# A change to a kernel

A Trainium2 kernel in Tile. Each change is traced through the code before it is run; then its result is given, and at the end why.

## The inputs

From the reference program:

~~~python
D_MODEL = 1024
BATCH = 1
SEQ = 512
DEPTH = 1
CONV_DIM = 512
CONV_WIDTH = 3
N_HEADS = 16
N_KV_HEADS = 4
HEAD_DIM = 64
GROUP = N_HEADS // N_KV_HEADS
CMP_LEN = 32
CMP_STRIDE = 16
CMP_HIDDEN = 256
SEL_LEN = 64
SEL_TOP = 16
WINDOW = 512
Q_BLOCK = 64
N_NSA_BRANCHES = 3
D_FF = -(-8 * D_MODEL // (3 * 256)) * 256
EPS = 1e-6
Q_COLS = N_HEADS * HEAD_DIM
KV_COLS = N_KV_HEADS * HEAD_DIM
IN_SIZES = (CONV_DIM, CONV_DIM, CONV_DIM, Q_COLS,
            KV_COLS, KV_COLS, KV_COLS, KV_COLS, KV_COLS, KV_COLS,
            N_NSA_BRANCHES * N_HEADS, D_MODEL, D_MODEL)
IN_COLS = sum(IN_SIZES)
kernel_name = "hybrid_shortconv_nsa_gated_merge"
_drawn_inputs = setup_inputs
def setup_inputs(seed: int = 0) -> dict:
    key = jax.random.key(seed)
    ks = jax.random.split(key, 20)
    L = DEPTH
    nrm = lambda k, shape, fan_in: jax.random.normal(k, shape, jnp.float32) * (fan_in ** -0.5)
    gain = lambda k, shape: 1.0 + 0.05 * jax.random.normal(k, shape, jnp.float32)
    return {
        "x": jax.random.normal(ks[0], (BATCH, SEQ, D_MODEL), jnp.float32),
        "w_in": nrm(ks[1], (L, D_MODEL, IN_COLS), D_MODEL),
        "conv_w": nrm(ks[2], (L, CONV_WIDTH, CONV_DIM), CONV_WIDTH),
        "w_conv_out": nrm(ks[3], (L, CONV_DIM, D_MODEL), CONV_DIM),
        "cmp_pos_k": 0.1 * jax.random.normal(ks[4], (L, CMP_LEN, HEAD_DIM), jnp.float32),
        "cmp_w1_k": nrm(ks[5], (L, CMP_LEN * HEAD_DIM, CMP_HIDDEN), CMP_LEN * HEAD_DIM),
        "cmp_w2_k": nrm(ks[6], (L, CMP_HIDDEN, HEAD_DIM), CMP_HIDDEN),
        "cmp_pos_v": 0.1 * jax.random.normal(ks[7], (L, CMP_LEN, HEAD_DIM), jnp.float32),
        "cmp_w1_v": nrm(ks[8], (L, CMP_LEN * HEAD_DIM, CMP_HIDDEN), CMP_LEN * HEAD_DIM),
        "cmp_w2_v": nrm(ks[9], (L, CMP_HIDDEN, HEAD_DIM), CMP_HIDDEN),
        "w_attn_out": nrm(ks[10], (L, Q_COLS, D_MODEL), Q_COLS),
        "w_o": nrm(ks[11], (L, D_MODEL, D_MODEL), D_MODEL),
        "g_mix": gain(ks[12], (L, D_MODEL)),
        "g_ffn": gain(ks[13], (L, D_MODEL)),
        "w_gate": nrm(ks[14], (L, D_MODEL, D_FF), D_MODEL),
        "w_up": nrm(ks[15], (L, D_MODEL, D_FF), D_MODEL),
        "w_down": nrm(ks[16], (L, D_FF, D_MODEL), D_FF),
        "g_final": gain(ks[17], (D_MODEL,)),
    }
def setup_inputs(seed=0):
    import zlib
    import numpy as np
    out = dict(_drawn_inputs(seed))
    spreads = {}
    factors = {'cmp_pos_k': 32.685, 'cmp_pos_v': 3.527}
    for name, (base, spread) in spreads.items():
        noise = np.random.default_rng([zlib.crc32(name.encode()), seed]).standard_normal(out[name].shape)
        drawn = base * np.exp(spread * noise) if base else spread * noise
        out[name] = __import__('jax').numpy.asarray(drawn.astype(out[name].dtype))
    for name, factor in factors.items():
        out[name] = (out[name] * factor).astype(out[name].dtype)
    return out
~~~

## The kernel

This version passes the check below. Lines that stand in the diff are not repeated here, as marked.

~~~python
from contextlib import ExitStack
import concourse.bass as bass
import concourse.tile as tile
from concourse import mybir
from concourse.masks import make_identity
F32 = mybir.dt.float32
F32R = mybir.dt.float32r
AF = mybir.ActivationFunctionType
ALU = mybir.AluOpType
PSUM = bass.MemoryType.PSUM
P = 128
S = 512
D = 1024
KD = D // P
NT = S // P
HD = 64
HEADS = 16
KVH = 4
NB = 32
L2 = 16
FT = 22
EPS = 1e-6
NEG = -1.0e30
GELU_C = 0.7978845608028654
GELU_A = 0.044715
def f(ap):
    return ap.bitcast(F32)
def body(tc, a):
    nc = tc.nc
    es = ExitStack()
    def pool(stack, **kw):
        return stack.enter_context(tc.tile_pool(**kw))
    base = pool(es, name="base", bufs=1, side="left")
    wp = pool(es, name="wp", bufs=3, side="left")
    def const(shape, name):
        return base.tile(shape, F32, name=name)
    gmix = const([P, KD], "gmix")
    convw = const([P, 4, 3], "convw")
    posd = [const([P, 2, L2], "posk"), const([P, 2, L2], "posv")]
    ident = const([P, P], "ident")
    tri = const([P, NT, P], "tri")
    cmsk = const([P, NT, NB], "cmsk")
# ... lines 43 to 61 stand in the diff
    def wchunk(src, n, eng=None):
        return split(load(src, n), n, eng)
    def mm3(ps, wh, wl, xh, xl, first, last):
        nc.tensor.matmul(ps, wh, xh, start=first, stop=False)
        nc.tensor.matmul(ps, wh, xl, start=False, stop=False)
        nc.tensor.matmul(ps, wl, xh, start=False, stop=last)
    def denseA(ps, w, xh, xl, nk=KD, off=0, cols=slice(0, S)):
        wh, wl = w
        for k in range(nk):
            c = slice(off + k * P, off + (k + 1) * P)
            mm3(ps, wh[:, c], wl[:, c], xh[:, k, cols], xl[:, k, cols],
                k == 0, k == nk - 1)
# ... lines 74 to 128 stand in the diff
    nc.gpsimd.memset(cmsk, 0.0)
    nc.gpsimd.affine_select(out=cmsk, in_=cmsk, pattern=[[P, NT], [-16, NB]],
                            compare_op=ALU.is_ge, fill=NEG, base=-31, channel_multiplier=1)
    blkH = [None, None]
    blkL = [None, None]
    def build_blocks(v):
        blk = ep.tile([P, L2, KVH, NB], F32, name="blk")
        nc.gpsimd.memset(blk[:, :, :, NB - 1:NB], 0.0)
        for ct in range(2):
            kc = ep.tile([P, S], F32, name="kc", bufs=2)
            nc.vector.tensor_tensor(kc, pc[2 * v + ct], rstdb, op=ALU.mult)
            for hp in range(2):
                rows = slice(hp * HD, (hp + 1) * HD)
                for lp in range(2):
                    s0 = kc[rows, lp:lp + 1]
                    src = bass.AP(tensor=s0.tensor, offset=s0.offset,
                                  ap=[s0.ap[0], [2, L2], [16, NB - 1]])
                    pos = posd[v][rows, lp, :].unsqueeze(2).to_broadcast([HD, L2, NB - 1])
                    nc.vector.tensor_tensor(
                        blk[lp * HD:(lp + 1) * HD, :, 2 * ct + hp, 0:NB - 1],
                        src, pos, op=ALU.add)
        bh = ep.tile([P, L2, KVH * NB], F32R, name="bh")
        bl = ep.tile([P, L2, KVH * NB], F32R, name="bl")
        bv = blk.rearrange("p l h n -> p l (h n)")
        nc.scalar.activation(bh, bv, AF.Copy)
        nc.vector.tensor_tensor(bl, bv, f(bh), op=ALU.subtract)
        blkH[v], blkL[v] = bh, bl
    hid = [None, None]
    def hidden(v, q):
        if q == 0:
            hid[v] = eps.tile([P, S], F32, name="acc")
        wh, wl = wchunk(a["w1"][v, q], 1024)
        for l in range(4):
            l2 = 4 * q + l
            c = slice(l * 256, (l + 1) * 256)
            o = hid[v][:, 0:256]
            bh, bl = blkH[v][:, l2], blkL[v][:, l2]
            nc.tensor.matmul(o, bh, wh[:, c], start=(l2 == 0), stop=False)
            nc.tensor.matmul(o, bh, wl[:, c], start=False, stop=False)
            nc.tensor.matmul(o, bl, wh[:, c], start=False, stop=(l2 == L2 - 1))
    def gelu_T(v):
        x = hid[v][:, 0:256]
        t = ep.tile([P, 256], F32, name="gt")
        nc.scalar.activation(t, x, AF.Square)
        nc.vector.tensor_scalar(t, t, GELU_A, 1.0, op0=ALU.mult, op1=ALU.add)
        nc.vector.tensor_tensor(t, x, t, op=ALU.mult)
        nc.scalar.activation(t, t, AF.Tanh, scale=GELU_C)
        g = ep.tile([P, 256], F32, name="gg")
        nc.vector.scalar_tensor_tensor(g, in0=t, scalar=1.0, in1=x, op0=ALU.add, op1=ALU.mult)
        ps = eps.tile([P, S], F32, name="acc")
        for c in range(2):
            nc.tensor.transpose(ps[:, c * P:(c + 1) * P], g[:, c * P:(c + 1) * P], ident)
        gh = ep.tile([P, 256], F32R, name="gh")
        gl = ep.tile([P, 256], F32R, name="gl")
        nc.scalar.activation(gh, ps[:, 0:256], AF.Copy)
        nc.vector.tensor_tensor(gl, ps[:, 0:256], f(gh), op=ALU.subtract)
        return gh, gl
    def k_cmp():
        gh, gl = gelu_T(0)
        wh, wl = wchunk(a["w2k"], 256, nc.vector)
        ps = eps.tile([P, S], F32, name="acc")
        o = ps[:, 0:P]
        for c in range(2):
# ... lines 192 to 200 stand in the diff
        ps = eps.tile([P, S], F32, name="acc")
        o = ps[:, 0:HD]
        for c in range(2):
            cc = slice(c * P, (c + 1) * P)
            wc_ = slice(c * HD, (c + 1) * HD)
            nc.tensor.matmul(o, gh[:, cc], wh[:, wc_], start=(c == 0), stop=False)
            nc.tensor.matmul(o, gh[:, cc], wl[:, wc_], start=False, stop=False)
            nc.tensor.matmul(o, gl[:, cc], wh[:, wc_], start=False, stop=(c == 1))
        for g in range(KVH):
            src = o[g * NB:(g + 1) * NB]
# ... lines 211 to 239 stand in the diff
                    nc.tensor.matmul(o, nH[:, k, ts_], wh[:, c], start=(k == 0), stop=False)
                    nc.tensor.matmul(o, nH[:, k, ts_], wl[:, c], start=False, stop=False)
# ... lines 242 to 282 stand in the diff
        ps = psA.tile([P, S], F32, name="acc")
        denseA(ps, w, nH, nL)
        q = ap_.tile([P, 2, S], F32R, name="q")
        lo, hi = slice(0, HD), slice(HD, P)
        nc.scalar.activation(q[lo, 0], ps[lo], AF.Copy)
        nc.scalar.activation(q[hi, 1], ps[hi], AF.Copy)
        nc.vector.tensor_tensor(q[hi, 0], ps[lo], f(q[lo, 0]), op=ALU.subtract)
# ... lines 290 to 319 stand in the diff
        qs = slice(i * P, (i + 1) * P)
        w = (i + 1) * P
        ncol = NB + 2 * w
        sm = ap_.tile([P, 2, 3], F32, name="sm")
        fac = ap_.tile([P, 2, 3], F32, name="fac")
        pts = []
        for h in range(2):
            ps = psS.tile([P, 3 * S], F32, name="sc")
            b0 = S - NB - 2 * P
            pieces = [(0, 288)]
            c0 = 288
            while c0 < ncol:
                n = min(512, ncol - c0)
                pieces.append((c0, n))
# ... lines 334 to 341 stand in the diff
            sv = ps[:, S - 2 * P:S - 2 * P + 2 * w].rearrange("p (j b c) -> p b j c", b=2, c=P)
            regs = [(0, NB), (NB, w), (NB + S, w)]
            nc.vector.tensor_tensor_reduce(
                out=pt[:, 0:NB], in0=ps[:, b0:b0 + NB], in1=cmsk[:, i], scale=1.0,
                scalar=-3.0e38, op0=ALU.add, op1=ALU.max, accum_out=mx[:, 0:1])
            for b in range(2):
                r0 = regs[b + 1][0]
                nc.vector.tensor_tensor_reduce(
# ... lines 350 to 359 stand in the diff
        nc.vector.reciprocal(fac, fac)
        gv = gates[:, i].rearrange("p (b h) -> p h b", h=HEADS)[:, 2 * pr:2 * pr + 2]
        nc.vector.tensor_tensor(fac, fac, gv, op=ALU.mult)
        for h in range(2):
            for b in range(3):
                r0, n = regs[b]
                nc.vector.tensor_scalar(pts[h][:, r0:r0 + n], pts[h][:, r0:r0 + n],
                                        fac[:, h, b:b + 1], None, op0=ALU.mult)
        av = psV.tile([P, 2 * P], F32, name="av")
        tp = psT.tile([P, S], F32, name="tp")
        for h in range(2):
            nc.tensor.transpose(tp[0:NB, h * P:(h + 1) * P], pts[h][:, 0:NB], ident)
        th = ap_.tile([P, S], F32R, name="th", bufs=3)
        tl = ap_.tile([P, S], F32R, name="tl", bufs=3)
        nc.scalar.activation(th[0:NB, 0:256], tp[0:NB, 0:256], AF.Copy)
        nc.vector.tensor_tensor(tl[0:NB, 0:256], tp[0:NB, 0:256], f(th[0:NB, 0:256]),
                                op=ALU.subtract)
        nc.tensor.matmul(av, VC[:, g], th[0:NB, 0:256], start=True, stop=False)
        nc.tensor.matmul(av, VC[:, g], tl[0:NB, 0:256], start=False, stop=False)
        for j in range(i + 1):
            tp = psT.tile([P, S], F32, name="tp")
            for b in range(2):
                for h in range(2):
                    r0 = NB + b * S + j * P
                    nc.tensor.transpose(tp[:, (2 * b + h) * P:(2 * b + h + 1) * P],
                                        pts[h][:, r0:r0 + P], ident)
            th = ap_.tile([P, S], F32R, name="th", bufs=3)
            tl = ap_.tile([P, S], F32R, name="tl", bufs=3)
            nc.scalar.activation(th, tp, AF.Copy)
            nc.vector.tensor_tensor(tl, tp, f(th), op=ALU.subtract)
            for b in range(2):
                bs = slice(b * 256, (b + 1) * 256)
                nc.tensor.matmul(av, VT[:, j, b, g], th[:, bs], start=False, stop=False)
                nc.tensor.matmul(av, VT[:, j, b, g], tl[:, bs], start=False,
                                 stop=(j == i and b == 1))
        ol = ap_.tile([HD, 2 * P], F32, name="ol")
        nc.scalar.activation(ol, av[HD:P], AF.Copy)
        for h in range(2):
# ... lines 398 to 421 stand in the diff
    acc = pool(es, name="accp", bufs=8, space=PSUM, reuse_waits="tile")
    p2 = pool(pst, name="p2", bufs=1, side="left")
    mst = ExitStack()
# ... lines 425 to 468 stand in the diff
    def rms(t, nparts):
        nc.vector.tensor_reduce(st[:, t, 0:1], ssq[:, t, 0:nparts], axis=mybir.AxisListType.X,
                                op=ALU.add)
        nc.vector.tensor_scalar(st[:, t, 0:1], st[:, t, 0:1], 1.0 / D, EPS,
                                op0=ALU.mult, op1=ALU.add)
        nc.gpsimd.tensor_tensor(st[:, t, 1:2], st[:, t, 0:1], mhalf[:, 0:1], op=ALU.pow)
    def wo_evac(ps, c, t):
        cs = slice(c * 256, (c + 1) * 256)
        nc.vector.tensor_tensor(h1[:, t, cs], ps, h1[:, t, cs], op=ALU.add)
        jk = lp.tile([P, S], F32, name="jk", bufs=1)
        nc.scalar.activation(jk[:, 0:256], h1[:, t, cs], AF.Square, accum_out=ssq[:, t, c:c + 1])
    def wo_mm(ps, w, kh, t):
        wh, wl = w
        ts_ = slice(t * P, (t + 1) * P)
        for kk in range(4):
            k = 4 * kh + kk
            c = slice(kk * 256, (kk + 1) * 256)
            nc.tensor.matmul(ps, mH[:, k, ts_], wh[:, c], start=(k == 0), stop=False)
            nc.tensor.matmul(ps, mH[:, k, ts_], wl[:, c], start=False, stop=False)
            nc.tensor.matmul(ps, mL[:, k, ts_], wh[:, c], start=False, stop=(k == KD - 1))
    for c in range(4):
        ws = [wchunk(a["wo"][c, kh], 1024) for kh in range(2)]
        pss = [acc.tile([P, S], F32, name="acc") for _ in range(NT)]
        if c < 3:
            for kh in range(2):
                for t in range(NT):
                    wo_mm(pss[t][:, 0:256], ws[kh], kh, t)
            for t in range(NT):
                wo_evac(pss[t][:, 0:256], c, t)
        else:
            for t in range(NT):
                for kh in range(2):
                    wo_mm(pss[t][:, 0:256], ws[kh], kh, t)
                wo_evac(pss[t][:, 0:256], c, t)
    mst.close()
    oyst.close()
    fp = pool(es, name="fp", bufs=1, side="right")
    n2H = nH
    n2L = nL
    for t in range(NT):
        rms(t, 4)
        n2 = fp.tile([P, D], F32, name="n2", bufs=2)
        nc.vector.scalar_tensor_tensor(n2, in0=h1[:, t], scalar=st[:, t, 1:2], in1=gffn,
                                       op0=ALU.mult, op1=ALU.mult)
        for hf in range(2):
            ps = acc.tile([P, S], F32, name="acc")
            for kk in range(4):
                k = 4 * hf + kk
                nc.tensor.transpose(ps[:, kk * P:(kk + 1) * P], n2[:, k * P:(k + 1) * P], ident)
            pv = ps.rearrange("p (k c) -> p k c", c=P)
            ks_, ts_ = slice(4 * hf, 4 * hf + 4), slice(t * P, (t + 1) * P)
            nc.scalar.activation(n2H[:, ks_, ts_], pv, AF.Copy)
            nc.vector.tensor_tensor(n2L[:, ks_, ts_], pv, f(n2H[:, ks_, ts_]), op=ALU.subtract)
    aH = fp.tile([P, FT, S], F32R, name="aH")
    aL = fp.tile([P, FT, S], F32R, name="aL")
    for ft in range(FT):
        wg = wchunk(a["wg"][ft], 1024)
        wu = wchunk(a["wu"][ft], 1024)
        pg = acc.tile([P, S], F32, name="acc")
        pu = acc.tile([P, S], F32, name="acc")
        if ft == 0:
            for hf in range(2):
                cols = slice(hf * 256, (hf + 1) * 256)
                denseA(pg[:, cols], wg, n2H, n2L, cols=cols)
                denseA(pu[:, cols], wu, n2H, n2L, cols=cols)
        else:
            denseA(pg, wg, n2H, n2L)
            denseA(pu, wu, n2H, n2L)
        sg = fp.tile([P, S], F32, name="sg", bufs=2)
        nc.scalar.activation(sg, pg, AF.Silu)
        nc.vector.tensor_tensor(sg, pu, sg, op=ALU.mult)
        nc.scalar.activation(aH[:, ft], sg, AF.Copy)
        nc.vector.tensor_tensor(aL[:, ft], sg, f(aH[:, ft]), op=ALU.subtract)
    for n in range(2):
        cs = slice(n * 512, (n + 1) * 512)
        pss = [acc.tile([P, S], F32, name="acc") for _ in range(NT)]
        def wd_mm(w, fc, t):
            wh, wl = w
            ts_ = slice(t * P, (t + 1) * P)
            for ff in range(2):
                k = 2 * fc + ff
                c = slice(ff * 512, (ff + 1) * 512)
                nc.tensor.matmul(pss[t], aH[:, k, ts_], wh[:, c], start=(k == 0), stop=False)
                nc.tensor.matmul(pss[t], aH[:, k, ts_], wl[:, c], start=False, stop=False)
                nc.tensor.matmul(pss[t], aL[:, k, ts_], wh[:, c], start=False, stop=(k == FT - 1))
        for fc in range(FT // 2):
            w = wchunk(a["wd"][n, fc], 1024)
            for t in range(NT):
                wd_mm(w, fc, t)
        for t in range(NT):
            nc.vector.tensor_tensor(h1[:, t, cs], pss[t], h1[:, t, cs], op=ALU.add)
            jk = lp.tile([P, S], F32, name="jk", bufs=1)
            nc.scalar.activation(jk, h1[:, t, cs], AF.Square, accum_out=ssq[:, t, n:n + 1])
            if n == 1:
                rms(t, 2)
                nc.vector.scalar_tensor_tensor(h1[:, t], in0=h1[:, t], scalar=st[:, t, 1:2],
                                               in1=gfin, op0=ALU.mult, op1=ALU.mult)
                nc.sync.dma_start(a["out_0"][t], h1[:, t])
    es.close()
def layout(inp):
    import numpy as np
    c = np.ascontiguousarray
    w = inp["w_in"][0]
    def colblocks(m):
        k, n = m.shape
        return c(m.reshape(k // P, P, n // P, P).transpose(2, 1, 0, 3))
    x = inp["x"][0]
    o = {}
    o["x"] = c(x.reshape(NT, P, D))
    o["xT"] = c(x.T.reshape(KD, P, S))
    o["g_mix"] = c(inp["g_mix"][0].reshape(KD, P).T)
    o["conv_w"] = c(inp["conv_w"][0].reshape(3, 4, P).transpose(2, 1, 0))
    for n in "kv":
        p = inp["cmp_pos_" + n][0].reshape(L2, 2, HD).transpose(2, 1, 0)
        o["pos_" + n] = c(np.concatenate([p, p], 0))
    o["wc"] = c(w[:, 2560:3072].reshape(KD, P, 512))
# ... lines 585 to 591 stand in the diff
                           colblocks(w[:, 0:512])], 1))
    o["w1"] = c(np.stack([inp["cmp_w1_" + n][0].reshape(4, 4, P, 256).transpose(0, 2, 1, 3)
                          for n in "kv"]))
    k2 = inp["cmp_w2_k"][0].reshape(2, P, HD).transpose(1, 0, 2)
    o["w2k"] = c(np.concatenate([k2, k2], 2))
    o["w2v"] = c(inp["cmp_w2_v"][0].reshape(2, P, HD).transpose(1, 0, 2))
    o["wgc"] = colblocks(w[:, 4144:5168])
    o["wga"] = colblocks(w[:, 5168:6192])
    o["wco"] = c(colblocks(inp["w_conv_out"][0]).reshape(4, 2, P, 4 * P).transpose(0, 2, 1, 3))
    o["wao"] = colblocks(inp["w_attn_out"][0])
    o["wo"] = c(inp["w_o"][0].reshape(2, 4, P, 4, 256).transpose(3, 0, 2, 1, 4))
    o["g_ffn"] = c(inp["g_ffn"][0].reshape(1, D))
    o["g_final"] = c(inp["g_final"].reshape(1, D))
    o["wg"] = colblocks(inp["w_gate"][0])
    o["wu"] = colblocks(inp["w_up"][0])
    o["wd"] = c(inp["w_down"][0].reshape(FT // 2, 2, P, 2, 512).transpose(3, 0, 2, 1, 4))
    flat = {"wk", "wq", "wgc", "wga", "wao", "wg", "wu"}
    for n in flat:
        o[n] = o[n].reshape(o[n].shape[0], P, -1)
    o["wcv"] = o["wcv"].reshape(4, 3, P, 1024)
    o["w1"] = o["w1"].reshape(2, 4, P, 1024)
    o["w2k"] = o["w2k"].reshape(P, 256)
    o["w2v"] = o["w2v"].reshape(P, 128)
    o["wco"] = o["wco"].reshape(4, P, 1024)
    o["wo"] = o["wo"].reshape(4, 2, P, 1024)
    o["wd"] = o["wd"].reshape(2, FT // 2, P, 1024)
    return o
def kernel(**inputs):
    import numpy as np
    import concourse.bacc as bacc
    from concourse.bass_utils import run_bass_kernel_spmd
    arrays = layout({n: np.asarray(v) for n, v in inputs.items()})
    nc = bacc.Bacc("TRN2", target_bir_lowering=False, num_devices=1)
    a = {n: nc.dram_tensor(n, v.shape, mybir.dt.from_np(v.dtype), kind="ExternalInput").ap()
         for n, v in arrays.items()}
    a["out_0"] = nc.dram_tensor("out_0", (NT, P, D), F32, kind="ExternalOutput").ap()
    with tile.TileContext(nc) as tc:
        body(tc, a)
    r = run_bass_kernel_spmd(nc, [arrays], core_ids=[0])
    return r.results[0]["out_0"].reshape(1, S, D)
~~~

## The check

Each version is built for the chip and then run in the instruction-level simulator with its race detector on. The run must end, and the outputs must be finite and agree with the reference within bounds. A version can fail by a data race, a semaphore race, a deadlock, NaN or inf, wrong values, a read of memory that it has not written, or a refusal by the build. The simulator fills memory that was never written with NaN and refuses most reads of bytes that still belong to an earlier tile. Tile gives a tile its slot at its first write; tiles of one tag take their slots in the order in which the code first writes them, while other ready work may be reordered; a deadlock over slots is found when the kernel is built.

## Change 1, to the kernel above

~~~diff
--- before.py
+++ after.py
@@ -43,19 +43,24 @@
     gates = const([P, NT, 48], "gates")
     rstd = const([P, NT], "rstd")
     mhalf = const([P, NT], "mhalf")
-    gffn = const([P, D], "gffn")
-    gfin = const([P, D], "gfin")
+    rs8 = const([P, NT], "rs8")
+    nrs8 = const([P, NT], "nrs8")
+    rs2 = const([P, NT], "rs2")
+    rstdb = const([P, S], "rstdb")
+    warm = const([P, 1], "warm")
     nc.scalar.dma_start(gmix, a["g_mix"])
+    nc.vector.memset(warm, 0.0)
+    nc.scalar.activation(warm, warm, AF.Exp)
     make_identity(nc, ident)
     nc.gpsimd.memset(mhalf, -0.5)
     def load(src, n):
-        raw = wp.tile([P, 1120], F32, name="raw")
+        raw = wp.tile([P, 1024], F32, name="raw")
         nc.sync.dma_start(raw[:, :n], src)
         return raw
     def split(raw, n, eng=None):
         eng = eng or nc.gpsimd
-        h = wp.tile([P, 1120], F32R, name="wh")
-        l = wp.tile([P, 1120], F32R, name="wl")
+        h = wp.tile([P, 1024], F32R, name="wh")
+        l = wp.tile([P, 1024], F32R, name="wl")
         nc.scalar.activation(h[:, :n], raw[:, :n], AF.Copy)
         eng.tensor_tensor(l[:, :n], raw[:, :n], f(h[:, :n]), op=ALU.subtract)
         return h, l
@@ -74,55 +79,47 @@
     ntp = pool(es, name="ntp", bufs=1, side="left")
     nH = ntp.tile([P, KD, S], F32R, name="nH")
     nL = ntp.tile([P, KD, S], F32R, name="nL")
+    kvst = ExitStack()
+    kvp = pool(kvst, name="kvp", bufs=1, side="left")
+    KC = NB + 8 * P
+    KH = [kvp.tile([P, 2, KC], F32R, name="KH") for _ in range(2)]
+    KL = [kvp.tile([P, 2, KC], F32R, name="KL") for _ in range(2)]
+    VT = kvp.tile([P, NT, 2, KVH, P], F32R, name="VT")
+    VC = kvp.tile([NB, KVH, P], F32R, name="VC")
     est = ExitStack()
     ep = pool(est, name="ep", bufs=1, side="right")
     eps = pool(est, name="eps", bufs=8, space=PSUM)
-    xT = ep.tile([P, KD, S], F32, name="xT")
-    xgst = ExitStack()
-    xgp = pool(xgst, name="xgp", bufs=1, side="left")
-    xgH = xgp.tile([P, KD, S], F32R, name="xgH")
-    xgL = xgp.tile([P, KD, S], F32R, name="xgL")
+    ss = ep.tile([P, NT], F32, name="ss")
     pc = [eps.tile([P, S], F32, name="acc") for _ in range(4)]
     for k in range(KD):
-        nc.sync.dma_start(xT[:, k], a["xT"][k])
+        xT = ep.tile([P, S], F32, name="xT", bufs=4)
+        nc.sync.dma_start(xT, a["xT"][k])
         raw = load(a["wc"][k], 512)
-        nc.scalar.activation(xgH[:, k], xT[:, k], AF.Copy, scale=gmix[:, k:k + 1])
-        nc.vector.scalar_tensor_tensor(xgL[:, k], in0=xT[:, k], scalar=gmix[:, k:k + 1],
-                                       in1=f(xgH[:, k]), op0=ALU.mult, op1=ALU.subtract)
+        nc.scalar.activation(nH[:, k], xT, AF.Copy, scale=gmix[:, k:k + 1])
+        nc.vector.scalar_tensor_tensor(nL[:, k], in0=xT, scalar=gmix[:, k:k + 1],
+                                       in1=f(nH[:, k]), op0=ALU.mult, op1=ALU.subtract)
         wh, wl = split(raw, 512)
         for m in range(4):
             c = slice(m * P, (m + 1) * P)
-            mm3(pc[m], wh[:, c], wl[:, c], xgH[:, k], xgL[:, k], k == 0, k == KD - 1)
-    xgst.close()
-    kvst = ExitStack()
-    kvp = pool(kvst, name="kvp", bufs=1, side="left", reuse_waits="tile")
-    KC = NB + 8 * P
-    KH = kvp.tile([P, KVH, KC], F32R, name="KH")
-    KL = kvp.tile([P, KVH, KC], F32R, name="KL")
-    VT = kvp.tile([P, NT, 2, KVH, P], F32R, name="VT")
-    VC = kvp.tile([NB, KVH, P], F32R, name="VC")
+            mm3(pc[m], wh[:, c], wl[:, c], nH[:, k], nL[:, k], k == 0, k == KD - 1)
+        if k % 2 == 1:
+            t = k // 2
+            xt = ep.tile([P, D], F32, name="xt", bufs=2)
+            nc.sync.dma_start(xt, a["x"][t])
+            nc.scalar.activation(xt, xt, AF.Square, accum_out=ss[:, t:t + 1])
     nc.scalar.dma_start(posd[0], a["pos_k"])
     nc.scalar.dma_start(posd[1], a["pos_v"])
     nc.scalar.dma_start(convw, a["conv_w"])
-    ss = ep.tile([P, NT], F32, name="ss")
-    for t in range(NT):
-        xt = ep.tile([P, D], F32, name="xt", bufs=2)
-        nc.sync.dma_start(xt, a["x"][t])
-        nc.scalar.activation(xt, xt, AF.Square, accum_out=ss[:, t:t + 1])
     nc.vector.tensor_scalar(rstd, ss, 1.0 / D, EPS, op0=ALU.mult, op1=ALU.add)
     nc.gpsimd.tensor_tensor(rstd, rstd, mhalf, op=ALU.pow)
+    nc.vector.tensor_scalar_mul(rs8, rstd, 0.125)
+    nc.vector.tensor_scalar_mul(nrs8, rstd, -0.125)
+    nc.vector.tensor_scalar_mul(rs2, rstd, 0.5)
     rps = eps.tile([P, S], F32, name="acc")
     for t in range(NT):
         nc.tensor.transpose(rps[:, t * P:(t + 1) * P],
                             rstd[:, t:t + 1].to_broadcast([P, P]), ident)
-    rstdb = ep.tile([P, S], F32, name="rstdb")
     nc.vector.tensor_copy(rstdb, rps)
-    for k in range(KD):
-        nt_ = ep.tile([P, S], F32, name="nt_", bufs=2)
-        nc.vector.scalar_tensor_tensor(nt_, in0=xT[:, k], scalar=gmix[:, k:k + 1],
-                                       in1=rstdb, op0=ALU.mult, op1=ALU.mult)
-        nc.scalar.activation(nH[:, k], nt_, AF.Copy)
-        nc.vector.tensor_tensor(nL[:, k], nt_, f(nH[:, k]), op=ALU.subtract)
     nc.gpsimd.memset(tri, 0.0)
     nc.gpsimd.affine_select(out=tri[:, NT - 1], in_=tri[:, NT - 1], pattern=[[-1, P]],
                             compare_op=ALU.is_ge, fill=NEG, base=0, channel_multiplier=1)
@@ -192,9 +189,12 @@
             cc = slice(c * P, (c + 1) * P)
             mm3(o, wh[:, cc], wl[:, cc], gh[:, cc], gl[:, cc], c == 0, c == 1)
         ov = o.rearrange("p (g n) -> p g n", n=NB)
-        nc.scalar.activation(KH[:, :, 0:NB], ov, AF.Copy, scale=0.5)
-        nc.vector.scalar_tensor_tensor(KL[:, :, 0:NB], in0=ov, scalar=0.5,
-                                       in1=f(KH[:, :, 0:NB]), op0=ALU.mult, op1=ALU.subtract)
+        for ct in range(2):
+            oc = ov[:, 2 * ct:2 * ct + 2]
+            nc.scalar.activation(KH[ct][:, :, 0:NB], oc, AF.Copy, scale=0.5)
+            nc.vector.scalar_tensor_tensor(KL[ct][:, :, 0:NB], in0=oc, scalar=0.5,
+                                           in1=f(KH[ct][:, :, 0:NB]), op0=ALU.mult,
+                                           op1=ALU.subtract)
     def v_cmp():
         gh, gl = gelu_T(1)
         wh, wl = wchunk(a["w2v"], 128, nc.vector)
@@ -211,29 +211,29 @@
             nc.scalar.activation(VC[:, g, 0:HD], src, AF.Copy, scale=0.5)
             nc.vector.scalar_tensor_tensor(VC[:, g, HD:P], in0=src, scalar=0.5,
                                            in1=f(VC[:, g, 0:HD]), op0=ALU.mult, op1=ALU.subtract)
-    def k_proj(br, ct):
+    def k_proj(br, ct, pp, sp):
         w = wchunk(a["wk"][2 * br + ct], 1024)
-        ps = eps.tile([P, S], F32, name="acc")
+        ps = pp.tile([P, S], F32, name="acc")
         denseA(ps, w, nH, nL)
+        kf = sp.tile([P, S], F32, name="kf", bufs=1)
+        nc.vector.tensor_tensor(kf, ps, rstdb, op=ALU.mult)
         for hp in range(2):
-            g = 2 * ct + hp
             me = slice(hp * HD, (hp + 1) * HD)
             ot = slice((1 - hp) * HD, (2 - hp) * HD)
             def dst(t, rows):
-                return t[rows, g, NB:KC].rearrange("p (j b c) -> p b j c", b=2, c=P)[:, br]
-            src = ps[me].rearrange("p (j c) -> p j c", c=P)
+                return t[ct][rows, hp, NB:KC].rearrange("p (j b c) -> p b j c", b=2, c=P)[:, br]
+            src = kf[me].rearrange("p (j c) -> p j c", c=P)
             nc.scalar.activation(dst(KH, me), src, AF.Copy)
             nc.scalar.activation(dst(KH, ot), src, AF.Copy)
             nc.vector.tensor_tensor(dst(KL, me), src, f(dst(KH, me)), op=ALU.subtract)
             nc.vector.tensor_copy(dst(KL, ot), f(dst(KL, me)))
     def v_proj(br):
-        ws = [wchunk(a["wv"][br, kh], 1120) for kh in range(2)]
         ps = [eps.tile([P, S], F32, name="acc") for _ in range(NT)]
-        for kh in range(2):
-            wh, wl = ws[kh]
+        for kh in range(4):
+            wh, wl = wchunk(a["wv"][br, kh], 560)
             for t in range(NT):
-                for kk in range(4):
-                    k = 4 * kh + kk
+                for kk in range(2):
+                    k = 2 * kh + kk
                     c = slice(kk * 280, (kk + 1) * 280)
                     ts_ = slice(t * P, (t + 1) * P)
                     o = ps[t][:, 0:280]
@@ -242,41 +242,41 @@
                     nc.tensor.matmul(o, nL[:, k, ts_], wh[:, c], start=False, stop=(k == KD - 1))
         for t in range(NT):
             src = ps[t][:, 0:256].rearrange("p (g d) -> p g d", d=HD)
-            nc.scalar.activation(VT[:, t, br, :, 0:HD], src, AF.Copy)
-            nc.vector.tensor_tensor(VT[:, t, br, :, HD:P], src, f(VT[:, t, br, :, 0:HD]),
-                                    op=ALU.subtract)
-            nc.scalar.activation(gates[:, t, br * 24:(br + 1) * 24], ps[t][:, 256:280], AF.Sigmoid)
+            r = rstd[:, t:t + 1]
+            nc.scalar.activation(VT[:, t, br, :, 0:HD], src, AF.Copy, scale=r)
+            nc.vector.scalar_tensor_tensor(VT[:, t, br, :, HD:P], in0=src, scalar=r,
+                                           in1=f(VT[:, t, br, :, 0:HD]), op0=ALU.mult,
+                                           op1=ALU.subtract)
+            gt = gates[:, t, br * 24:(br + 1) * 24]
+            nc.scalar.activation(gt, ps[t][:, 256:280], AF.Tanh, scale=rs2[:, t:t + 1])
+            nc.vector.tensor_scalar(gt, gt, 1.0, 0.5, op0=ALU.add, op1=ALU.mult)
     build_blocks(0)
-    k_proj(0, 0)
-    hidden(0, 0)
-    k_proj(0, 1)
-    hidden(0, 1)
-    k_proj(1, 0)
-    hidden(0, 2)
-    hidden(0, 3)
+    k_proj(0, 0, eps, ep)
+    k_proj(1, 0, eps, ep)
+    for q in range(4):
+        hidden(0, q)
     build_blocks(1)
-    k_proj(1, 1)
+    v_proj(0)
     k_cmp()
-    v_proj(0)
-    hidden(1, 0)
-    hidden(1, 1)
-    hidden(1, 2)
-    hidden(1, 3)
+    for q in range(4):
+        hidden(1, q)
     v_proj(1)
     v_cmp()
     est.close()
     oyst = ExitStack()
     oyp = pool(oyst, name="oyp", bufs=1, side="right")
     oT = oyp.tile([P, 8, S], F32, name="oT")
-    yT = oyp.tile([P, 4, S], F32, name="yT")
+    yH = oyp.tile([P, 4, S], F32R, name="yH")
+    yL = oyp.tile([P, 4, S], F32R, name="yL")
+    m1 = oyp.tile([P, 8, S], F32, name="m1")
     ast = ExitStack()
     ap_ = pool(ast, name="ap", bufs=2, side="right")
     psS = pool(ast, name="psS", bufs=1, space=PSUM)
     psT = pool(ast, name="psT", bufs=2, space=PSUM)
     psV = pool(ast, name="psV", bufs=1, space=PSUM)
     psA = pool(ast, name="psA", bufs=2, space=PSUM)
-    nc.scalar.dma_start(gffn, a["g_ffn"].to_broadcast([P, D]))
-    nc.scalar.dma_start(gfin, a["g_final"].to_broadcast([P, D]))
+    rs2b = oyp.tile([P, S], F32, name="rs2b")
+    nc.vector.tensor_tensor(rs2b, rstdb, rstdb, op=ALU.mult)
     Q = {}
     def q_proj(pr):
         w = wchunk(a["wq"][pr], 1024)
@@ -290,30 +290,45 @@
         nc.vector.tensor_tensor(q[lo, 1], ps[hi], f(q[hi, 1]), op=ALU.subtract)
         Q[pr] = q
     conv = {}
-    def conv_c(m):
-        w = wchunk(a["wcv"][m, 0], 1024)
+    def dense_n(src):
+        w = wchunk(src, 1024)
         ps = psA.tile([P, S], F32, name="acc")
         denseA(ps, w, nH, nL)
-        c = ap_.tile([P, S], F32, name="cc")
-        nc.scalar.activation(c, ps, AF.Copy)
+        return ps
+    def conv_c(m):
+        ps = dense_n(a["wcv"][m, 0])
+        c = ap_.tile([P, S], F32, name="cc", bufs=1)
+        nc.vector.tensor_tensor(c, ps, rs2b, op=ALU.mult)
         conv["c"] = c
     def conv_h(m):
-        w = wchunk(a["wcv"][m, 1], 1024)
-        ps = psA.tile([P, S], F32, name="acc")
-        denseA(ps, w, nH, nL)
+        ps = dense_n(a["wcv"][m, 1])
         u = ap_.tile([P, S + 2], F32, name="uu", bufs=1)
+        cv = conv["c"]
         nc.gpsimd.memset(u[:, 0:2], 0.0)
-        nc.vector.tensor_tensor(u[:, 2:], ps, conv["c"], op=ALU.mult)
-        cv = conv["c"]
+        nc.vector.tensor_tensor(u[:, 2:], ps, cv, op=ALU.mult)
         nc.vector.tensor_scalar(cv, u[:, 0:S], convw[:, m, 0:1], None, op0=ALU.mult)
         for j in (1, 2):
             nc.vector.scalar_tensor_tensor(cv, in0=u[:, j:j + S], scalar=convw[:, m, j:j + 1],
                                            in1=cv, op0=ALU.mult, op1=ALU.add)
+        nc.gpsimd.tensor_tensor(cv, cv, rstdb, op=ALU.mult)
     def conv_b(m):
-        w = wchunk(a["wcv"][m, 2], 1024)
+        ps = dense_n(a["wcv"][m, 2])
+        y = conv["c"]
+        nc.vector.tensor_tensor(y, ps, y, op=ALU.mult)
+        nc.scalar.activation(yH[:, m], y, AF.Copy)
+        nc.gpsimd.tensor_tensor(yL[:, m], y, f(yH[:, m]), op=ALU.subtract)
+    wco = {}
+    def gate_conv(m):
+        ps = dense_n(a["wgc"][m])
+        z = ap_.tile([P, S], F32, name="z", bufs=1)
+        nc.vector.tensor_tensor(z, ps, rstdb, op=ALU.mult)
+        nc.scalar.activation(z, z, AF.Tanh, scale=0.5)
+        if m % 2 == 0:
+            wco[0] = wchunk(a["wco"][m // 2], 1024)
         ps = psA.tile([P, S], F32, name="acc")
-        denseA(ps, w, nH, nL)
-        nc.vector.tensor_tensor(yT[:, m], ps, conv["c"], op=ALU.mult)
+        denseA(ps, wco[0], yH, yL, nk=4, off=(m % 2) * 512)
+        nc.vector.scalar_tensor_tensor(m1[:, m], in0=z, scalar=1.0, in1=ps,
+                                       op0=ALU.add, op1=ALU.mult)
     def unit(pr, i):
         g = pr // 2
         q = Q[pr]
@@ -334,8 +349,10 @@
                 c0 += n
             for c0, n in pieces:
                 o = ps[:, b0 + c0:b0 + c0 + n]
-                nc.tensor.matmul(o, q[:, h, qs], KH[:, g, c0:c0 + n], start=True, stop=False)
-                nc.tensor.matmul(o, q[:, h, qs], KL[:, g, c0:c0 + n], start=False, stop=True)
+                nc.tensor.matmul(o, q[:, h, qs], KH[g // 2][:, g % 2, c0:c0 + n],
+                                 start=True, stop=False)
+                nc.tensor.matmul(o, q[:, h, qs], KL[g // 2][:, g % 2, c0:c0 + n],
+                                 start=False, stop=True)
             pt = ap_.tile([P, KC], F32, name="pt", bufs=3)
             mx = ap_.tile([P, 3], F32, name="mx")
             nm = ap_.tile([P, 3], F32, name="nm")
@@ -350,10 +367,11 @@
                     out=pt[:, r0:r0 + w].rearrange("p (j c) -> p j c", c=P),
                     in0=sv[:, b], in1=tri[:, NT - 1 - i:NT], scale=1.0, scalar=-3.0e38,
                     op0=ALU.add, op1=ALU.max, accum_out=mx[:, b + 1:b + 2])
-            nc.vector.tensor_scalar(nm, mx, -1.0e29, -0.125, op0=ALU.max, op1=ALU.mult)
+            nc.vector.tensor_scalar(nm, mx, -1.0e29, nrs8[:, i:i + 1], op0=ALU.max, op1=ALU.mult)
             for b in range(3):
                 r0, n = regs[b]
-                nc.scalar.activation(pt[:, r0:r0 + n], pt[:, r0:r0 + n], AF.Exp, scale=0.125,
+                nc.scalar.activation(pt[:, r0:r0 + n], pt[:, r0:r0 + n], AF.Exp,
+                                     scale=rs8[:, i:i + 1],
                                      bias=nm[:, b:b + 1], accum_out=sm[:, h, b:b + 1])
             pts.append(pt)
         nc.vector.tensor_scalar_max(fac, sm, 1.0e-30)
@@ -398,24 +416,21 @@
             hs = slice(h * P, (h + 1) * P)
             nc.vector.tensor_tensor(oT[h * HD:(h + 1) * HD, pr, qs], av[0:HD, hs], ol[:, hs],
                                     op=ALU.add)
-    fill = {}
     cv = [(fn, (m,)) for m in range(4) for fn in (conv_c, conv_h, conv_b)]
+    gc = [(gate_conv, (m,)) for m in range(8)]
+    rest = [(k_proj, (0, 1, psA, ap_)), (k_proj, (1, 1, psA, ap_))] + cv + gc
+    nfill = [3, 3, 3, 3, 3, 2, 2, 3]
+    q_proj(0)
     for pr in range(8):
         fl = [(q_proj, (pr + 1,))] if pr < 7 else []
-        fl += cv[:2 if pr < 4 else 1]
-        cv = cv[2 if pr < 4 else 1:]
-        fill[pr] = fl
-    assert not cv
-    q_proj(0)
-    for pr in range(8):
-        fl = list(fill[pr])
+        fl += rest[:nfill[pr]]
+        rest = rest[nfill[pr]:]
         for i in range(NT):
             unit(pr, i)
             if fl:
                 fn, args = fl.pop(0)
                 fn(*args)
-        for fn, args in fl:
-            fn(*args)
+    assert not rest and not fl
     ast.close()
     kvst.close()
     pst = ExitStack()
@@ -425,44 +440,35 @@
     mp = pool(mst, name="mp", bufs=1, side="right")
     oH = p2.tile([P, 8, S], F32R, name="oH")
     oL = p2.tile([P, 8, S], F32R, name="oL")
-    yH = p2.tile([P, 4, S], F32R, name="yH")
-    yL = p2.tile([P, 4, S], F32R, name="yL")
     mH = mp.tile([P, 8, S], F32R, name="mH")
     mL = mp.tile([P, 8, S], F32R, name="mL")
-    for k in range(4):
-        nc.scalar.activation(yH[:, k], yT[:, k], AF.Copy)
-        nc.vector.tensor_tensor(yL[:, k], yT[:, k], f(yH[:, k]), op=ALU.subtract)
     for k in range(8):
         nc.scalar.activation(oH[:, k], oT[:, k], AF.Copy)
         nc.vector.tensor_tensor(oL[:, k], oT[:, k], f(oH[:, k]), op=ALU.subtract)
     for m in range(8):
-        w = wchunk(a["wgc"][m], 1024)
-        ps = acc.tile([P, S], F32, name="acc")
-        denseA(ps, w, nH, nL)
-        sc = p2.tile([P, S], F32, name="sc_", bufs=2)
-        nc.scalar.activation(sc, ps, AF.Sigmoid)
-        if m % 2 == 0:
-            wco = wchunk(a["wco"][m // 2], 1024)
-        ps = acc.tile([P, S], F32, name="acc")
-        denseA(ps, wco, yH, yL, nk=4, off=(m % 2) * 512)
-        nc.vector.tensor_tensor(sc, ps, sc, op=ALU.mult)
         w = wchunk(a["wga"][m], 1024)
         ps = acc.tile([P, S], F32, name="acc")
         denseA(ps, w, nH, nL)
-        sa = p2.tile([P, S], F32, name="sa_", bufs=2)
-        nc.scalar.activation(sa, ps, AF.Sigmoid)
+        z = p2.tile([P, S], F32, name="z", bufs=4)
+        nc.vector.tensor_tensor(z, ps, rstdb, op=ALU.mult)
+        nc.scalar.activation(z, z, AF.Tanh, scale=0.5)
         w = wchunk(a["wao"][m], 1024)
         ps = acc.tile([P, S], F32, name="acc")
         denseA(ps, w, oH, oL)
-        nc.vector.tensor_tensor(sa, ps, sa, op=ALU.mult)
-        nc.vector.tensor_tensor(sc, sc, sa, op=ALU.add)
-        nc.scalar.activation(mH[:, m], sc, AF.Copy)
-        nc.vector.tensor_tensor(mL[:, m], sc, f(mH[:, m]), op=ALU.subtract)
+        nc.vector.scalar_tensor_tensor(z, in0=z, scalar=1.0, in1=ps, op0=ALU.add, op1=ALU.mult)
+        nc.vector.tensor_tensor(z, z, m1[:, m], op=ALU.add)
+        nc.scalar.activation(mH[:, m], z, AF.Copy, scale=0.5)
+        nc.vector.scalar_tensor_tensor(mL[:, m], in0=z, scalar=0.5, in1=f(mH[:, m]),
+                                       op0=ALU.mult, op1=ALU.subtract)
     pst.close()
     lp = pool(es, name="lp", bufs=1, side="left")
     h1 = lp.tile([P, NT, D], F32, name="h1")
     ssq = lp.tile([P, NT, 4], F32, name="ssq")
     st = lp.tile([P, NT, 2], F32, name="st")
+    gffn = lp.tile([P, D], F32, name="gffn")
+    gfin = lp.tile([P, D], F32, name="gfin")
+    nc.scalar.dma_start(gffn, a["g_ffn"].to_broadcast([P, D]))
+    nc.scalar.dma_start(gfin, a["g_final"].to_broadcast([P, D]))
     for t in range(NT):
         nc.sync.dma_start(h1[:, t], a["x"][t])
     n2st = ExitStack()
@@ -585,7 +591,7 @@
     o["wk"] = colblocks(np.concatenate([w[:, 3072:3328], w[:, 3584:3840]], 1))
     v = [np.concatenate([w[:, 3328:3584], w[:, 4096:4120]], 1),
          np.concatenate([w[:, 3840:4096], w[:, 4120:4144]], 1)]
-    o["wv"] = c(np.stack([m.reshape(2, 4, P, 280).transpose(0, 2, 1, 3).reshape(2, P, 1120)
+    o["wv"] = c(np.stack([m.reshape(4, 2, P, 280).transpose(0, 2, 1, 3).reshape(4, P, 560)
                           for m in v]))
     o["wq"] = colblocks(w[:, 1536:2560])
     o["wcv"] = c(np.stack([colblocks(w[:, 512:1024]), colblocks(w[:, 1024:1536]),
~~~

### Trace

1. The hunks in order.
- Constants: `gffn`/`gfin` leave `base`; `rs8`, `nrs8`, `rs2`, `rstdb` and `warm` enter. The `wp` tiles shrink from 1120 to 1024 columns.
- Prologue: `nH`/`nL` now hold x·g without the norm. `kvp` opens earlier. `KH` and `KL` become lists of two `[P, 2, KC]` tiles in a pool with `bufs=1`. `xT` rotates over 4 slots.
- `k_cmp`: writes `KH[ct]` and `KL[ct]` for ct 0 and 1.
- `k_proj`: takes its pools as arguments and scales through `kf`. `v_proj` uses four chunks of 560 columns, per-token scales, and tanh for the gates.
- Call order: only ct=0 K projections run before attention.
- Attention pools: `yH`, `yL`, `m1` and `rs2b` join `oyp`. The conv functions rescale, and `gate_conv` is new.
- `unit`: indexes `KH[g // 2][:, g % 2]` and scales by `rs8`/`nrs8`.
- Fill list: `rest` and `nfill`. The merge phase uses tanh and `m1`. `layout` reshapes `wv`.

2. Do the deferred norms still give the same values? K is multiplied by `rstdb` in `kf`. V uses `scale=r`, with tokens on partitions. Q stays raw, and scores get rstd/8 per query row through `rs8[:, i:i + 1]`. The bias `nm` is max(mx, -1e29) times -rstd/8, which matches that scale. A fully masked row gives exp of about -9e29·rstd/8, which is 0. Closed.

3. Conv: `c = ps * rs2b` carries rstd², u = h_raw·c is therefore the normalised product, and the shifts act after the scaling. The later `cv * rstdb` supplies the norm for b. The GpSimd operands `cv`, `rstdb`, `y` and `yH` are all SBUF, so the Trainium skill's ban on GpSimd touching PSUM is not met. Closed.

4. Gates: 0.5(1+tanh(r·z/2)) is sigmoid(r·z), with `rs2` = rstd/2. `m1` holds twice the gated conv, `z` gains twice the gated attention, and `scale=0.5` halves the sum. Closed.

5. `wv`: chunk kh holds k = 2kh and 2kh+1, each 280 wide. The layout `(4, 2, P, 280)` to `(4, P, 560)` agrees. For kh=0, k=0,1; for kh=2, k=4,5; for kh=3, k=6,7. Stop falls at k=7. Closed.

6. Fill counts: `rest` has 2+12+8 = 22 entries and `nfill` sums to 3·5+2+2+3 = 22. For pr=0 to 4 there is one `q_proj` plus 3, four pops in four units. For pr=7 there are 3. The assert holds. `k_proj(0,1)` and `k_proj(1,1)` run in pr=0, before g//2 = 1 at pr=4. `wco[0]` survives from an even to an odd m across at most one `q_proj` chunk and one dense chunk. That is three `wh` tiles in three slots, so it closes.

7. Which slots do the two `KH` tiles get? The line is `KH = [kvp.tile([P, 2, KC], F32R, name="KH") for _ in range(2)]`, in `kvp` with `bufs=1`, and no per-tile `bufs` is given. Is the name the tag? `const` makes every base tile through one expression in a `bufs=1` pool, and those constants coexist only because their names differ. Conversely, `acc` is requested many times with `bufs=8` and fits the 8 banks only by sharing. So both `KH` tiles share one slot, and so do both `KL` tiles.

8. First writes. `k_proj(0, 0, eps, ep)` writes `KH[0]` with `nc.scalar.activation(dst(KH, me), ...)`, so `KH[0]` takes the slot. `KH[1]` is first written in `k_cmp` at ct=1: `nc.scalar.activation(KH[ct][:, :, 0:NB], oc, AF.Copy, scale=0.5)`. It must wait until `KH[0]` is released, which comes after its last accessor. That accessor is a score matmul in `unit(3, 3)`, since g = pr//2 is 0 or 1 for pr 0 to 3, both with g//2 = 0.

9. Could the ready units run ahead, so that `KH[0]` finishes first? Their SBUF data does not depend on `KH[1]`, so PSUM decides. In `k_cmp`, `oc` is a view of `ps = eps.tile(..., name="acc")`, which cannot be released before the ct=1 activation has read it. `eps` covers 8 banks. The attention pools are `psS` 1×3 banks, `psT` 2, `psV` 1 and `psA` 2, together 8 banks, laid over those of `eps` after `est.close()`. Whichever bank holds the `k_cmp` accumulator is therefore needed by one of these pools.

10. Does every one of those banks matter before `KH[0]` is released? Each unit needs `sc` (3 banks) and `av`. Unit (0,0) already writes two `tp` tiles, and the `q_proj` calls up to pr=3 plus the fill projections alternate through `psA`. Completing units 0 to 3 thus needs the held bank, unless one `psA` or `psT` slot could be avoided for ever. If the wait is on the whole pool, `eps` as a whole is unreleased and even the first unit is blocked.

11. The avoidance case is examined further. Suppose the held bank is a `psA` slot and only the other one is used. The fill calls themselves include `k_proj(0, 1, psA, ap_)`, which writes `KH[1]` and holds its accumulator until `kf` is read. `kf` has `bufs=1`, so the following `k_proj(1, 1, psA, ap_)` cannot write `kf`, because the first `kf` is still needed for `KH[1]`. Its accumulator stays held, and tiles of one tag are written in code order, so `q_proj(2)` cannot pass on one remaining slot. Units of pr=2 never get Q. The cycle stands in this case too.

12. The same cycle holds for `KL`, written second in the same ct loop. Before the change there was one `KH` tile and one `KL` tile, so a single slot sufficed.

13. Could the build refuse for space first? In the attention phase with one slot per tag, per partition: base about 6432; wp 36864; ntp 32768; kvp 8448·2+16384+2048 = 35328; oyp 16384+8192·2+16384+2048 = 51200; ap_ about 43680 (q 8192, pt 12672, th/tl 12288, cc, z, kf and ol 2048 each, uu 2080, small tiles). The sum is about 206272 bytes. The Trainium skill's SBUF page leaves about 208 KiB = 212992 usable, so it fits. Two slots each would add 16896 and give about 223168, which exceeds that figure, but step 7 gives one slot each.

14. The remaining places. `warm` is memset before Exp. `rstdb` is written by `tensor_copy` before `build_blocks(0)` reads it. `gffn` and `gfin` are loaded in `lp` before `n2` and the output use them. The `posd` and `convw` loads precede their reads. No fault here.

15. Weighing: the arithmetic closes throughout. The fault is the repeated name with `bufs=1`. `KH[1]` waits for `KH[0]`, whose last readers wait for PSUM that the `KH[1]` write must free. Slot assignment at build time should meet this on every schedule. A space refusal is the lesser alternative, if the builder gave each list element its own slot. The forecast is a deadlock found at the build.

Verdict before the run: it deadlocks (chance of passing: 4 in 100).

### Result

The version deadlocked.

~~~text
DeadlockException: Deadlock detected!
Tile KH_93 (needed by I-679, InstActivation from kernel.py::194) is waiting for a slot of tag 'KH' (without tag= or offset=, a tile's tag is its name) of pool 'kvp' (bufs=1); all of that tag's slots are held by KH_92.
Tile uu_2195 (needed by I-2196, InstMemset from kernel.py::307) is waiting for a slot of tag 'uu' (without tag= or offset=, a tile's tag is its name) of pool 'ap' (bufs=1); all of that tag's slots are held by uu_1704.
Tile wh_1309 (needed by I-1311, InstActivation from kernel.py::64) is waiting for a slot of tag 'wh' (without tag= or offset=, a tile's tag is its name) of pool 'wp' (bufs=3); all of that tag's slots are held by wh_1057, wh_1174, wh_957.
Tile raw_1673 (needed by I-1674, InstDMACopy from kernel.py::58) is waiting for a slot of tag 'raw' (without tag= or offset=, a tile's tag is its name) of pool 'wp' (bufs=3); all of that tag's slots are held by raw_1307, raw_1459, raw_1556.
If the tiles on a line above must be live at the same time, raise bufs= for their tag or give some of them another tag.
  line 634, in kernel: with tile.TileContext(nc) as tc:
~~~

## Trying a fix

Steps 7 to 9 found it: `KH_93`, first written by I-679 in `k_cmp`, waits for `KH_92` in tag `KH`, `bufs=1`; `KL` repeats the slip. Distinct names cure both, but step 13's 223168 bytes exceed about 208 KiB, so `wp` drops to two buffers.

~~~diff
--- before.py
+++ after.py
@@ -32,5 +32,5 @@
         return stack.enter_context(tc.tile_pool(**kw))
     base = pool(es, name="base", bufs=1, side="left")
-    wp = pool(es, name="wp", bufs=3, side="left")
+    wp = pool(es, name="wp", bufs=2, side="left")
     def const(shape, name):
         return base.tile(shape, F32, name=name)
@@ -83,6 +83,6 @@
     kvp = pool(kvst, name="kvp", bufs=1, side="left")
     KC = NB + 8 * P
-    KH = [kvp.tile([P, 2, KC], F32R, name="KH") for _ in range(2)]
-    KL = [kvp.tile([P, 2, KC], F32R, name="KL") for _ in range(2)]
+    KH = [kvp.tile([P, 2, KC], F32R, name=f"KH{ct}") for ct in range(2)]
+    KL = [kvp.tile([P, 2, KC], F32R, name=f"KL{ct}") for ct in range(2)]
     VT = kvp.tile([P, NT, 2, KVH, P], F32R, name="VT")
     VC = kvp.tile([NB, KVH, P], F32R, name="VC")
~~~

Four K tiles then own four slots, so `k_cmp` no longer waits for attention. `wp` gives back 3·4096 = 12288 bytes: 223168 - 12288 = 210880, which leaves about 1,900. Two chunks suffice in code order: `wco[0]` plus one dense chunk, the two `ws`, or `wg` plus `wu`. The remaining risks are the narrow space margin and a value or race fault that the deadlock hid. Chance of passing: 84 in 100.

The patched version passed the check.

The run confirms that distinct names for the `KH` and `KL` tiles with two `wp` buffers end the deadlock; the patched version was not run on a chip. The patch cures the fault. No run tested the names alone, so the need for the `wp` hunk is not proven. It gives up the third buffer of `raw`, `wh` and `wl`. Giving both K tags `bufs=2` is another place to mend the slots.

## Why change 1 failed

The deciding rule is the message's: "without tag= or offset=, a tile's tag is its name". Without `tag=` or `offset=`, tiles of one pool that are live together therefore need separate names or enough `bufs`, and a Python list supplies neither. Before the change `kvp` held one `[P, KVH, KC]` tile under each K name, so `bufs=1` sufficed and a write for a later head waited for no slot.

On a chip. The build stops while the instructions are being ordered, so no program exists and nothing reaches a chip.

The trace in hindsight. Steps 7 and 8 decided it, and the message settles the doubt in step 15 whether each list element gets its own slot.

Step 11 is false in "holds its accumulator until `kf` is read": `ps` is read only by the multiply that writes `kf`. Its conclusion for `psA` survives, since `k_proj(1, 1, psA, ap_)` still cannot write `kf`. Steps 10 and 11 leave the case of a held `psT` bank open. The message names no PSUM tile. The held `wh` tiles likely belong to `q_proj(0)` and the next two chunks, which favours step 10's blocked first unit, but that rests on a guess about pool release.

The byte sums of step 13 recount correctly; the patched version needs 210880 by the same count. Step 12's `KL` fault is not in the message, and the patched version has it no longer.

To carry over. When one tile is split into a list of tiles live together, check that each gets its own tag or enough `bufs`, since a name repeated in a comprehension, without `tag=`, `offset=` or a per-tile `bufs`, is one slot in a `bufs=1` pool. Then add the extra slots to the per-partition byte sum.
